# Two modulated attention-and-MLP layers followed by two gated differential-attention layers

A Trainium2 kernel in Tile, and a series of changes to it. Each change is traced through the code, then its result is given.

The kernel keeps a residual `x` of four 128-token tiles in SBUF and runs two `first_layer` passes (grouped-query and latent attention, band pooling, MLP), then the second layers, which write the 256-token output. Weights stream in one fixed list, `_order()`, through five `raw` slots. Projection and MLP weights are split into high and low parts for three-product matmuls, while most modulation weights are taken raw by `mod_acc` and summed on `V`, `S` and `G`. Python generators in `Sides` interleave the order in which code is emitted, and `tick`, `drain` and `until` decide what is emitted before what. Tracked tile dependencies order the engines, and pools with a fixed number of slots per tag bound how far the work runs ahead.

## The inputs

The reference program's inputs, by name, type and shape:

~~~text
x: float32 [1, 256, 1024]
c: float32 [1, 1024]
ctx: float32 [1, 256, 1024]
c_ctx: float32 [1024]
w_mod: float32 [2, 1024, 6144]
b_mod: float32 [2, 6144]
g_norm1: float32 [2, 1024]
g_norm2: float32 [2, 1024]
w_in: float32 [2, 1024, 1312]
g_q_gqa: float32 [2, 64]
g_k_gqa: float32 [2, 64]
g_cq: float32 [2, 256]
g_ckv: float32 [2, 128]
w_uq: float32 [2, 256, 576]
w_ukv: float32 [2, 128, 768]
g_q_mla: float32 [2, 96]
g_k_mla: float32 [2, 96]
w_pool: float32 [2, 4, 64, 64]
ls_pool: float32 [2, 256]
w_out: float32 [2, 1024, 1024]
w_mlp1: float32 [2, 1024, 4096]
w_mlp2: float32 [2, 4096, 1024]
positions_2: int32 [1, 256]
norm_g_2: float32 [2, 1024]
w_in_2: float32 [2, 1024, 10256]
q_norm_g_2: float32 [2, 64]
k_norm_g_2: float32 [2, 64]
lambda_qk_2: float32 [2, 4, 64]
attn_norm_g_2: float32 [2, 128]
w_out_a_2: float32 [2, 1024, 1024]
conv_w_2: float32 [2, 4, 1024]
conv_b_2: float32 [2, 1024]
igate_b_2: float32 [2, 8]
fgate_b_2: float32 [2, 8]
mlstm_norm_g_2: float32 [2, 128]
w_out_b_2: float32 [2, 1024, 1024]
w_o_2: float32 [2, 1024, 1024]
~~~

## The kernel

This version passes the check below. Parts that the changes do not touch are left out, as marked.

~~~python
import math
from contextlib import ExitStack, contextmanager
import concourse.bass as bass
import concourse.tile as tile
from concourse import mybir
from concourse._compat import with_exitstack
F32 = mybir.dt.float32
F32R = mybir.dt.float32r
I32 = mybir.dt.int32
AF = mybir.ActivationFunctionType
ALU = mybir.AluOpType
AX = mybir.AxisListType
P = 128
D = 1024
KD = 8
EPS = 1e-6
NEG = -1e30
SPL = [0, 1024, 2048, 3072, 4096, 5120, 6144, 6152, 6160, 7184, 8208, 9232]
WINDOWS = (2, 4, 8, 16)
QPERM = (0, 3, 1, 4, 2, 5)
def _units():
    u = []
# ... lines 23 to 56 left out
_UNITS, _TOTAL = _units()
# ... lines 58 to 60 left out
_BQK = (6, 7)
_CK = [("c", 8), ("cc", 8)]
# ... lines 63 to 66 left out
_COL, _NCOL = {}, 0
# ... lines 68 to 70 left out
_RK = [("gq", 64), ("gk", 64), ("gqm", 96), ("gkm", 96), ("qn", 64), ("kn", 64), ("lam", 256)]
_ROW, _NROW = {}, 0
# ... lines 73 to 75 left out
_KC = [("ident", 128), ("mask", 128), ("maskT", 128), ("rope", 192), ("inv", 32)]
_CON, _NCON = {}, 0
# ... lines 78 to 80 left out
class Sides:
    def __init__(self):
        self.live = []
    def spawn(self, gen, delay=0):
        h = {"gen": gen, "wait": delay, "done": False}
        self.live.append(h)
        return h
    def _step(self, h):
        try:
            h["wait"] = next(h["gen"]) or 1
        except StopIteration:
            h["done"] = True
            self.live.remove(h)
    def tick(self, n=1):
        for _ in range(n):
            for h in list(self.live):
                if h["done"]:
                    continue
                h["wait"] -= 1
                if h["wait"] <= 0:
                    self._step(h)
    def drain(self, *hs):
        n = 0
        while any(not h["done"] for h in hs):
            self.tick()
            n += 1
            assert n < 5000, "sides that never end"
def until(*hs):
    while any(not h["done"] for h in hs):
        yield 1
def _order():
    def mod(i, *ss, fs=(0, 1)):
        r = []
        for s in ss:
            for f in fs:
                for q in range(4):
                    r += [("raw", ("mod", i, t, f, q), 1) for t in (s if isinstance(s, tuple) else (s,))]
        return r
    def mix(ws, raws, start=0, every=1):
        res = []
        raws = list(raws)
        for n, w in enumerate(ws):
            res.append(w)
            if n >= start and (n - start) % every == 0 and raws:
                res += raws[:2]
                raws = raws[2:]
        return res + raws
    def inw(i):
        return [("w", ("in", i, g, h), 4) for g in range(3) for h in range(2)]
    def up(i):
        return [("w", ("ukv", i), 1), ("w", ("uq", i), 2)]
    def outw(i):
        return [("w", ("out", i, a, h), 4) for a in range(2) for h in range(2)]
    def mlp(i):
        r = []
        for q in range(4):
            r += [("w", ("m1", i, q * 4 + f), 8) for f in range(4)]
            r += [("w", ("m2", i, q, a, h), 4) for a in range(2) for h in range(2)]
        return r
    w0 = inw(0)
    o = mod(0, (1, 0), fs=(0,)) + w0[:1] + mod(0, (1, 0), fs=(1,))
    o += mix(w0[1:], mod(0, 2), 1) + up(0) + [("raw", ("pool", 0), 1)] + mod(0, 3)
    o += mix(outw(0), mod(0, 4)) + mix(mlp(0), mod(0, 5) + mod(1, 0, 1, 3, 4), 0)
    o += mix(inw(1), mod(1, 2), 1) + up(1) + [("raw", ("pool", 1), 1)] + outw(1) + mix(mlp(1), mod(1, 5), 0)
    for i in range(2):
        def a2(*gs):
            return [("w", ("in2", i, g, h), 4) for g in gs for h in range(2)]
# ... lines 148 to 155 left out
def tile_kernel(ctx: ExitStack, tc: tile.TileContext, wp, xall, cols_d, rows_d, brow_d, con_d, band_d, pos_d, out):
    nc = tc.nc
    V, S, G, T = nc.vector, nc.scalar, nc.gpsimd, nc.tensor
    RAW, RING, LAG = 5, 4, 250
    const = ctx.enter_context(tc.tile_pool(name="const", bufs=1))
    xp = ctx.enter_context(tc.tile_pool(name="xp", bufs=1))
    rawp = ctx.enter_context(tc.tile_pool(name="rawp", bufs=RAW))
    hlp = ctx.enter_context(tc.tile_pool(name="hlp", bufs=RING))
    bigp = ctx.enter_context(tc.tile_pool(name="bigp", bufs=10))
    up = ctx.enter_context(tc.tile_pool(name="up", bufs=4))
    tmpp = ctx.enter_context(tc.tile_pool(name="tmpp", bufs=3))
    rowp = ctx.enter_context(tc.tile_pool(name="rowp", bufs=3))
    smp = ctx.enter_context(tc.tile_pool(name="smp", bufs=12))
    ps_a = ctx.enter_context(tc.tile_pool(name="ps_a", bufs=4, space=bass.MemoryType.PSUM))
    ps_w = ctx.enter_context(tc.tile_pool(name="ps_w", bufs=3, space=bass.MemoryType.PSUM))
    ps_m = ctx.enter_context(tc.tile_pool(name="ps_m", bufs=1, space=bass.MemoryType.PSUM))
    uid = [0]
    def nm(s):
        uid[0] += 1
        return f"{s}_{uid[0]}"
    def acc_ps():
        return ps_a.tile([P, 512], F32, tag="acc", name=nm("acc"))
    def md_ps():
        return ps_m.tile([P, 512], F32, tag="md", name=nm("md"))
    def wk_ps():
        return ps_w.tile([P, 512], F32, tag="wk", name=nm("wk"))
    def big(cols_=2048, dt=F32, n="big"):
        return bigp.tile([P, cols_], dt, tag="big", name=nm(n))
    def ut(cols_=512, n="u"):
        return up.tile([P, cols_], F32, tag="u", name=nm(n))
    def tmp(cols_=512, dt=F32, n="tmp"):
        return tmpp.tile([P, cols_], dt, tag="tmp", name=nm(n))
    def et(n="e"):
        return tmpp.tile([P, 512], F32, tag="e", name=nm(n))
    def ptt(n="pt"):
        return tmpp.tile([P, 512], F32, tag="pt", name=nm(n))
    def row4(n="row", dt=F32):
        return rowp.tile([P, 1024], dt, tag="row", name=nm(n))
    def sm(cols_, n="sm"):
        return smp.tile([P, cols_], F32, tag="sm", name=nm(n))
    @contextmanager
    def later(n):
        p = tc.cur_priority
        tc.cur_priority = p + n
        yield
        tc.cur_priority -= n
    sides = Sides()
    spawn, tick, drain = sides.spawn, sides.tick, sides.drain
    con = const.tile([P, _NCON], F32, name="con")
    cols = const.tile([P, _NCOL], F32, name="cols")
    x = xp.tile([P, 4, D], F32, name="x")
# ... lines 207 to 211 left out
    def load_rows(i):
        rowt[0] = const.tile([P, _NROW], F32, tag="rows", name=nm("rows"))
        nc.sync.dma_start(rowt[0], rows_d[i])
    def cn(key, n):
        return con[:, _CON[key]:_CON[key] + n]
    def col(key, n):
        return cols[:, _COL[key]:_COL[key] + n]
    def rw(key, n):
        return rowt[0][:, _ROW[key]:_ROW[key] + n]
    ident = cn("ident", 128)
    identr = const.tile([P, P], F32R, name="identr")
    maskr = const.tile([P, 2, P], F32R, name="maskr")
    ones = const.tile([P, P], F32, name="ones")
    G.memset(ones, 1.0)
    nhalf = const.tile([P, 16], F32, name="nhalf")
    G.memset(nhalf, -0.5)
    class Weights:
# ... lines 229 to 243 left out
        def pump_dma(self):
            while self.first < len(self.parts) and self.done[self.first]:
                self.first += 1
            while self.dma_at < min(len(self.parts), self.first + RAW):
                key, k, m, w, _ = self.parts[self.dma_at]
                off, n = _UNITS[key]
                t = rawp.tile([P, m * w], F32, tag="raw", name=nm("raw"))
# ... lines 251 to 253 left out
        def pump(self):
            self.pump_dma()
            while self.split_at < len(self.halves) and self.split_at - self.cons_at < RING:
# ... lines 257 to 260 left out
                h = hlp.tile([P, m * w], F32R, tag="wh", name=nm("wh"))
                l = hlp.tile([P, m * w], F32R, tag="wl", name=nm("wl"))
# ... lines 263 to 269 left out
        def wait_ready(self):
            n = 0
            while self.cons_at not in self.ready:
                self.pump()
                if self.cons_at not in self.ready:
                    yield 1
                    n += 1
                    assert n < 1000, self.parts[self.halves[self.cons_at]]
        def kt(self, key):
            if not self.cur:
                assert self.parts[self.halves[self.cons_at]][0] == key, (self.parts[self.halves[self.cons_at]], key)
                for _ in self.wait_ready():
                    tick()
                self.cur = list(self.ready.pop(self.cons_at))
            return self.cur.pop(0)
# ... lines 285 to 303 left out
        def release(self):
            self.cons_at += 1
            self.pump()
        def used(self):
            if not self.cur:
                self.cons_at += 1
                self.pump()
        def take(self, key, part):
            n = self.at[(key, part)]
            while n not in self.raw:
                self.pump()
                if n not in self.raw:
                    yield 1
            return self.raw[n]
        def finish(self, key, part):
            n = self.at[(key, part)]
            del self.raw[n]
            self.done[n] = True
            self.pump()
    W = Weights(_order())
    def split_into(h, l, src):
        S.copy(h, src)
        V.tensor_tensor(l, src, h.bitcast(F32), ALU.subtract)
    def scaled_split(h, l, src, sc):
        S.activation(h, src, AF.Copy, scale=sc)
        V.scalar_tensor_tensor(l, src, sc, h.bitcast(F32), ALU.mult, ALU.subtract)
    def mm3(ps, a, b, start, stop):
        T.matmul(ps, a[0], b[1], start=start, stop=False)
        T.matmul(ps, a[0], b[0], start=False, stop=False)
        T.matmul(ps, a[1], b[0], start=False, stop=stop)
    def rsqrt(ms, n, tag="sm"):
        r = sm(n, "rs")
        if n <= 6:
            G.tensor_tensor(r, ms, nhalf[:, 0:n], ALU.pow)
            return r
        t = sm(n, "rt")
        V.tensor_scalar(r.bitcast(I32), ms.bitcast(I32), 1, None, ALU.logical_shift_right)
        V.tensor_scalar(r.bitcast(I32), r.bitcast(I32), -1.0, 1597463007.0, ALU.mult, ALU.add)
        for _ in range(3):
            V.tensor_tensor(t, ms, r, ALU.mult)
            V.scalar_tensor_tensor(t, t, -0.5, r, ALU.mult, ALU.mult)
            V.scalar_tensor_tensor(r, t, 1.5, r, ALU.add, ALU.mult)
        return r
    def rsqrt_mean(ss, n, d):
        m = sm(n, "ms")
        V.tensor_scalar(m, ss, 1.0 / d, EPS, ALU.mult, ALU.add)
        return rsqrt(m, n)
    def sumsq(dst, src):
        junk = tmp(src.shape[-1], n="junk")
        S.activation(junk, src, AF.Square, accum_out=dst)
    def group_ss(dst, src, ng):
        n = src.shape[-1]
        sq = tmp(n, n="sq")
        G.tensor_tensor(sq, src, src, ALU.mult)
        V.tensor_reduce(dst, sq.rearrange("p (g d) -> p g d", g=ng), AX.X, ALU.add)
    def hl_tiles(ntok, n, ks=KD):
        per = 2048 // ntok
        made = {}
        def view(k):
            b = k // per
            if b not in made:
                made[b] = (big(2048, F32R, n + "h"), big(2048, F32R, n + "l"))
            j = k % per
            return made[b][0][:, j * ntok:(j + 1) * ntok], made[b][1][:, j * ntok:(j + 1) * ntok]
        return view
    def group(lhs, tiles, keys, nk, ncols, evac):
        accs = [acc_ps() for _ in tiles]
        total = len(keys) * nk
        k = 0
        for key in keys:
            for _ in range(nk):
                w = W.kt(key)
                h, l = lhs(k)
                for a, t in zip(accs, tiles):
                    mm3(a[:, 0:ncols], (h[:, t:t + P], l[:, t:t + P]), w, k == 0, k == total - 1)
                W.used()
                k += 1
                tick()
        for j, a in enumerate(accs):
            evac(j, a)
    def group_by_sets(lhs, sets, keys, nk, ncols, evac, before=None):
        ws = W.hold(keys, nk)
        for s, tiles in enumerate(sets):
# ... lines 387 to 399 left out
    def pair(v, a=2):
        return v.rearrange("p (a d) -> p a d", a=a)
# ... lines 402 to 410 left out
    cboth = const.tile([P, 8, 2], F32, name="cboth")
    modc = [[const.tile([P, 4, 8], F32, name=f"modc{i}{s}") for s in range(2)] for i in range(2)]
    def mod_pe(i, ss, f):
        pss = [wk_ps() for _ in ss]
        for q in range(4):
            for ps, s in zip(pss, ss):
                raw = yield from W.take(("mod", i, s, f, q), 0)
                for kk in range(2):
                    k = 2 * q + kk
                    T.matmul(ps[0:2, :], cboth[:, k, :], raw[:, kk * 512:(kk + 1) * 512], start=k == 0, stop=k == 7)
                W.finish(("mod", i, s, f, q), 0)
                yield 1
        for ps, s in zip(pss, ss):
            j = {0: 0, 1: 1, 3: 2, 4: 3}[s]
            b = _COL[("bmod", i)] + 8 * s + 4 * f
            row = tmp(512, n="mrow")
            S.copy(row[0:2, :], ps[0:2, :])
            pc = wk_ps()
            for ft in range(4):
                T.transpose(pc[:, 2 * ft:2 * ft + 2], row[0:2, ft * P:(ft + 1) * P], ident[0:2, 0:2])
            for st in range(2):
                V.tensor_tensor(modc[i][st][:, j, 4 * f:4 * f + 4], pc[:, 0:8].rearrange("p (f s) -> p f s", s=2)[:, :, st],
                                cols[:, b:b + 4], ALU.add)
        yield 1
    def mod_acc(i, s, f, streams, first=None):
        accs = {st: smp.tile([P, 512], F32, tag="macc", name=nm("macc"), bufs=2) for st in streams}
        for q in range(4):
            src = yield from W.take(("mod", i, s, f, q), 0)
            with later(LAG):
                for kk in range(2):
                    k = 2 * q + kk
                    v = src[:, kk * 512:(kk + 1) * 512]
                    for n, st in enumerate(streams):
                        c, acc = cboth[:, k, st:st + 1], accs[st]
                        prev = first if k == 0 else acc
                        if n == len(streams) - 1:
                            if prev is None:
                                S.activation(acc, v, AF.Copy, scale=c)
                            else:
                                S.activation(v, v, AF.Copy, scale=c)
                                G.tensor_tensor(acc, v, prev, ALU.add)
                        elif prev is None:
                            V.tensor_scalar(acc, v, c, None, ALU.mult)
                        else:
                            V.scalar_tensor_tensor(acc, v, c, prev, ALU.mult, ALU.add)
            W.finish(("mod", i, s, f, q), 0)
            yield 1
        return accs
    def mod_cols(i, s, f, streams, wait=4):
        accs = yield from mod_acc(i, s, f, streams)
        def reduce():
            j = {0: 0, 1: 1, 3: 2, 4: 3}[s]
            b = _COL[("bmod", i)] + 8 * s + 4 * f
            for st in streams:
                ps = md_ps()
                for ft in range(4):
                    T.matmul(ps[:, 2 * ft:2 * ft + 2], accs[st][:, ft * P:(ft + 1) * P], ones[:, 0:2], start=True, stop=True)
                V.tensor_tensor(modc[i][st][:, j, 4 * f:4 * f + 4], ps[:, 0:8].rearrange("p (f s) -> p f s", s=2)[:, :, 0],
                                cols[:, b:b + 4], ALU.add)
            yield 1
        reductions.append(spawn(reduce(), wait))
    def mod_gate(i, s, streams, res, wait=4):
        for f in range(2):
            b0 = smp.tile([P, 512], F32, tag="b0", name=nm("b0"), bufs=1)
            G.memset(b0, 0.0)
            c0 = (s // 3) * D + f * 512
            nc.sync.dma_start(b0[0:1, :], brow_d[i:i + 1, c0:c0 + 512])
            accs = yield from mod_acc(i, s, f, streams, b0)
            def reduce(f, accs):
                for st in streams:
                    if f == 0:
                        res[st] = row4("gate")
                    ps = md_ps()
                    T.matmul(ps, ones, accs[st], start=True, stop=True)
                    S.copy(res[st][:, f * 512:(f + 1) * 512], ps)
                yield 1
            reductions.append(spawn(reduce(f, accs), wait))
    def mod_both(i, s, streams):
        for f in range(2):
            yield from mod_cols(i, s, f, streams)
    reductions = []
    def reduced():
        yield from until(*reductions)
        reductions.clear()
    def mod_scale(i, st, j, gkey):
        a = smp.tile([P, 8], F32, tag="ma", name=nm("ma"), bufs=4)
        V.scalar_tensor_tensor(a, modc[i][st][:, j, :], 1.0, col((gkey, i), 8), ALU.add, ALU.mult)
        return a
    rope_c = cn("rope", 192).rearrange("p (t c) -> p t c", t=2)
    def normalised(t, r=None):
# ... lines 501 to 511 left out
        return res
    def modulated(dst, off, w, src, a, b, flip=False):
        f = tmp(w, n="f")
        if flip:
# ... lines 516 to 521 left out
    def norm_T(base, dst, off, a, b, after=()):
        yield from until(*after)
        xs = [normalised(base), normalised(base + 1)]
        yield 1
        for k in range(KD):
            ps = wk_ps()
            for j in range(2):
                T.transpose(ps[:, j * P:(j + 1) * P], xs[j][k // 4][:, (k % 4) * P:(k % 4 + 1) * P], ident)
            modulated(dst(k), off, 256, ps[:, 0:256], a[:, k:k + 1], b[:, k:k + 1], k % 2 == 1)
            if k % 2:
                yield 1
    def first_layer(i, hT, late):
        last = i == 1
        load_rows(i)
        qs = const.tile([P, 2, 2, 2, 64], F32, tag="tab", name=nm("tab"))
        gq8 = const.tile([P, 64], F32, tag="gq8", name=nm("gq8"))
        gqm = const.tile([P, 96], F32, tag="gqm", name=nm("gqm"))
        mt = const.tile([P, 2, 2, 32], F32, tag="mt", name=nm("mt"))
        krs = const.tile([P, 4, 33], F32, tag="krs", name=nm("krs"))
        V.tensor_scalar(gq8, rw("gq", 64), 0.125, None, ALU.mult)
        V.tensor_scalar(gqm, rw("gqm", 96), 96.0 ** -0.5, None, ALU.mult)
        for t in range(2):
# ... lines 544 to 553 left out
            G.tensor_copy(mt[:, t, 1, 16:32], sg)
        tall = [0, 1, 2, 3]
        tq = [2, 3] if last else tall
        streams = ((2, 0),) if last else ((0, 1), (2, 0))
        gate1 = {}
        h_gate1 = spawn(mod_gate(i, 2, (0,) if last else (0, 1), gate1), 4)
        A = big(2048, F32, "A")
        kT = A[:, 0:512]
        vg = A[:, 512:1024].rearrange("p (t c) -> p t c", t=4)
        pin = A[:, 1024:2048].rearrange("p (t c) -> p t c", t=4)
        vm = big(1536, F32, "vm").rearrange("p (t c) -> p t c", t=4)
        cqr = big(2048, F32R, "cqr")
        cqh, cql = (cqr[:, a * 1024:(a + 1) * 1024].rearrange("p (k t) -> p k t", k=2) for a in range(2))
        ckr = row4("ckr", F32R)
        ckh, ckl = ckr[:, 0:512], ckr[:, 512:1024]
        Bq = big(1536, F32, "Bq").rearrange("p (h t) -> p h t", h=3)
        def chain_kv(us):
            n = len(us)
            ss = sm(4 * n, "ssk")
            s3 = ss.rearrange("p (t c) -> p t c", t=n)
            for j, u in enumerate(us):
                sq = tmp(416, n="sq")
                G.tensor_tensor(sq[:, 0:128], u[:, 0:128], u[:, 0:128], ALU.mult)
                V.tensor_reduce(s3[:, j, 0:2], pair(sq[:, 0:128]), AX.X, ALU.add)
                sumsq(s3[:, j, 2:3], u[:, 256:384])
# ... lines 579 to 599 left out
            for j, u in enumerate(us):
                pt = wk_ps()
                T.transpose(pt[:, 0:P], u[:, 0:128], ident)
                T.transpose(pt[:, P:2 * P], u[:, 256:384], ident)
                V.tensor_copy(kT[:, j * P:(j + 1) * P], pt[:, 0:P])
                scaled_split(ckh[:, j * P:(j + 1) * P], ckl[:, j * P:(j + 1) * P], pt[:, P:2 * P], gk)
                yield 1
        def chain_q(us):
            n = len(us)
            ss = sm(6 * n, "ssq")
            for j, u in enumerate(us):
                group_ss(ss[:, 6 * j:6 * j + 6], u[:, 0:384], 6)
            yield 1
            r = rsqrt_mean(ss, 6 * n, 64)
            for j, u in enumerate(us):
                u3 = u[:, 0:384].rearrange("p (g d) -> p g d", g=6)
                V.tensor_tensor(u3, u3, r[:, 6 * j:6 * j + 6].unsqueeze(2).to_broadcast([P, 6, 64]), ALU.mult)
                if tq[j] >= 2:
                    rope_tok(u3, u3, 6, 32, pair(qs[:, tq[j] - 2, 0, 0, :]), pair(qs[:, tq[j] - 2, 0, 1, :]))
                else:
                    G.tensor_tensor(u3, u3, gq8.unsqueeze(1).to_broadcast([P, 6, 64]), ALU.mult)
                yield 1
            for j, u in enumerate(us):
                pt = wk_ps()
                for h in range(3):
                    T.transpose(pt[:, h * P:(h + 1) * P], u[:, h * P:(h + 1) * P], ident)
                t = tq[j]
                S.copy(Bq[:, :, t * P:(t + 1) * P], pt[:, 0:384].rearrange("p (h t) -> p h t", h=3))
                yield 1
        def chain_cq(us):
            n = len(us)
            ss = sm(n, "ssc")
            for j, u in enumerate(us):
                sumsq(ss[:, j:j + 1], u[:, 0:256])
            r = rsqrt_mean(ss, n, 256)
            for j, u in enumerate(us):
                V.tensor_scalar(u[:, 0:256], u[:, 0:256], r[:, j:j + 1], None, ALU.mult)
            yield 1
            for j, u in enumerate(us):
                t = tq[j]
                pt = wk_ps()
                for k in range(2):
                    T.transpose(pt[:, k * P:(k + 1) * P], u[:, k * P:(k + 1) * P], ident)
                for k in range(2):
                    scaled_split(cqh[:, k, t * P:(t + 1) * P], cql[:, k, t * P:(t + 1) * P], pt[:, k * P:(k + 1) * P],
                                 col(("gcq", i), 2)[:, k:k + 1])
                yield 1
        chains = []
        def in_group(g, tiles, ncols, chain, make, parts):
            us = []
            def ev(j, ps):
                u = make()
                for view, c0, c1 in parts:
                    S.copy(view(tiles[j]), ps[:, c0:c1])
                S.copy(u, ps[:, 0:u.shape[-1]])
                us.append(u)
            keys = [("in", i, g, 0), ("in", i, g, 1)]
            if g == 0 and last:
                group_by_sets(hT, [[0, P], [2 * P, 3 * P]], keys, 4, ncols, ev, lambda s: drain(hs1[s]))
            else:
                group(hT, [t * P for t in tiles], keys, 4, ncols, ev)
            chains.append(spawn(chain(us)))
        in_group(0, tall, 416, chain_kv, lambda: ut(416, "uin"), [(lambda t: vg[:, t, :], 128, 256)])
        free = [et, et, et, ptt]
        in_group(1, tq, 448, chain_q, lambda: free.pop()("uin")[:, 0:384], [(lambda t: pin[:, t, 0:64], 384, 448)])
        drain(chains[0])
        in_group(2, tq, 448, chain_cq, lambda: ut(256, "uin"), [(lambda t: pin[:, t, 64:256], 256, 448)])
        drain(chains[0])
        kmb, qmb = ([big(2048, F32, n) for _ in range(2)] for n in ("km", "qm"))
        kmT, qmT = ([v[:, 0:1536].rearrange("p (h t) -> p h t", h=3) for v in two] for two in (kmb, qmb))
        wkv = W.kt(("ukv", i))
        uks = []
        for t in tall:
            pk, pv = acc_ps(), acc_ps()
            lt = (ckh[:, t * P:(t + 1) * P], ckl[:, t * P:(t + 1) * P])
            mm3(pk[:, 0:384], lt, (wkv[0][:, 0:384], wkv[1][:, 0:384]), True, True)
            mm3(pv[:, 0:384], lt, (wkv[0][:, 384:768], wkv[1][:, 384:768]), True, True)
            u = (kmb + qmb)[t][:, 1536:1920]
            S.copy(u, pk[:, 0:384])
            uks.append(u)
            S.copy(vm[:, t, :], pv[:, 0:384])
        W.used()
        def chain_km():
            ss = sm(24, "ssm")
            for j, u in enumerate(uks):
                group_ss(ss[:, 6 * j:6 * j + 6], u, 6)
                V.tensor_scalar(ss[:, 6 * j:6 * j + 6], ss[:, 6 * j:6 * j + 6], krs[:, j, 32:33], None, ALU.add)
                yield 1
            r = rsqrt_mean(ss, 24, 96)
            yield 2
            for j, u in enumerate(uks):
                u3 = u.rearrange("p (g d) -> p g d", g=6)
                V.tensor_tensor(u3, u3, r[:, 6 * j:6 * j + 6].unsqueeze(2).to_broadcast([P, 6, 64]), ALU.mult)
                kk = []
                for g2 in range(2):
                    ktok = tmp(288, n="ktok").rearrange("p (g d) -> p g d", g=3)
                    G.tensor_tensor(ktok[:, :, 64:96], krs[:, j, 0:32].unsqueeze(1).to_broadcast([P, 3, 32]),
                                    r[:, 6 * j + 3 * g2:6 * j + 3 * g2 + 3].unsqueeze(2).to_broadcast([P, 3, 32]), ALU.mult)
                    V.tensor_tensor(ktok[:, :, 0:64], u3[:, 3 * g2:3 * g2 + 3, :],
                                    rw("gkm", 96)[:, 0:64].unsqueeze(1).to_broadcast([P, 3, 64]), ALU.mult)
                    kk.append(ktok)
                yield 2
                for g2 in range(2):
                    pt = wk_ps()
                    for h in range(3):
                        T.transpose(pt[0:96, h * P:(h + 1) * P], kk[g2][:, h, :], ident)
                    S.copy(kmT[g2][0:96, :, j * P:(j + 1) * P], pt[0:96, 0:384].rearrange("p (h t) -> p h t", h=3))
                yield 1
        h_km = spawn(chain_km())
        def chain_uq(some):
            us = []
            for t, g2, pq in some:
                u = ut(288, "uq")
                S.copy(u, pq[:, 0:288])
                us.append(u)
            ss = sm(6, "ssu")
            for j, u in enumerate(us):
                group_ss(ss[:, 3 * j:3 * j + 3], u, 3)
            yield 2
            r = rsqrt_mean(ss, 6, 96)
            yield 2
            for j, u in enumerate(us):
                t, g2, _ = some[j]
                u3 = u.rearrange("p (g d) -> p g d", g=3)
                V.tensor_tensor(u3, u3, r[:, 3 * j:3 * j + 3].unsqueeze(2).to_broadcast([P, 3, 96]), ALU.mult)
                G.tensor_tensor(u3, u3, gqm.unsqueeze(1).to_broadcast([P, 3, 96]), ALU.mult)
                if t >= 2:
                    rope_tok(u3[:, :, 64:96], u3[:, :, 64:96], 3, 16, pair(mt[:, t - 2, 0, :]), pair(mt[:, t - 2, 1, :]))
                yield 1
            yield 1
            for j, u in enumerate(us):
                t, g2, _ = some[j]
                u3 = u.rearrange("p (g d) -> p g d", g=3)
                pt = wk_ps()
                for h in range(3):
                    T.transpose(pt[0:96, h * P:(h + 1) * P], u3[:, h, :], ident)
                S.copy(qmT[g2][0:96, :, t * P:(t + 1) * P],
                                                 pt[0:96, 0:384].rearrange("p (h t) -> p h t", h=3))
                yield 1
        def latent_queries():
            yield from until(*chains)
            ws = []
            for k in range(2):
                yield from W.wait_ready()
                ws += W.ready.pop(W.cons_at)
                if len(ws) == 2:
                    break
                W.cons_at += 1
            made = []
            for t in tq:
                if len(made) > 1:
                    yield from until(made[-2])
                pend = []
                for g2 in range(2):
                    pq = acc_ps()
                    for k in range(2):
                        mm3(pq[:, 0:288], (cqh[:, k, t * P:(t + 1) * P], cql[:, k, t * P:(t + 1) * P]),
                            (ws[k][0][:, g2 * 288:(g2 + 1) * 288], ws[k][1][:, g2 * 288:(g2 + 1) * 288]), k == 0, k == 1)
                    pend.append((t, g2, pq))
                made.append(spawn(chain_uq(pend)))
                yield 4
            W.used()
            yield from until(*made)
        h_uq = spawn(latent_queries())
        def mods2():
            for s in (3, 4):
                yield from mod_both(0, s, (0, 1))
        mixT = hl_tiles(512, "mix")
        def attention(pairs):
            n = len(pairs)
            st_ = {}
            po = {}
            def stage_s(j):
# ... lines 773 to 775 left out
                for ps, q, k in zip(pss, pr["q"], pr["k"]):
                    T.matmul(ps[:, 0:w], q, k, start=True, stop=True)
                st_[j] = {"ps": pss}
            def stage_m(j):
# ... lines 780 to 794 left out
            def stage_t(j):
                pr, d = pairs[j], st_[j]
                nk = pr["nk"]
                d["PT"] = []
                for a, ev in enumerate(d["e"]):
                    if nk == 4 or a == 0:
                        pt, PT = acc_ps(), ptt("PT")
                    c0 = 0 if nk == 4 else 256 * a
                    for k in range(nk):
                        T.transpose(pt[:, c0 + k * P:c0 + (k + 1) * P], ev[:, k * P:(k + 1) * P], ident)
                    if nk == 4 or a == 1:
                        S.copy(PT, pt)
                    d["PT"].append(PT[:, c0:c0 + nk * P])
            def stage_v(j):
                pr, d = pairs[j], st_.pop(j)
                nk, base, qt = pr["nk"], pr["base"], pr["qt"]
                outs = []
                for m, part in pr["out"]:
                    key = (base, m // 2)
                    if key not in po:
                        po[key] = acc_ps()
                    c0 = 256 * (m % 2) + qt * P
                    outs.append(po[key][part * 64:part * 64 + 64, c0:c0 + P])
                for k in range(nk):
                    for a, o in enumerate(outs):
# ... lines 820 to 837 left out
        def head_pairs(base, st, m0, q, k, v):
            nk = 4 if st == 0 else 2
            res = []
            for ha in range(3):
                hs_ = (ha, ha + 3)
                for qt in range(2):
                    t0 = (base + qt) * P
                    res.append(dict(base=base, qt=qt, nk=nk, m0=m0, last=ha == 2 and qt == 1,
                                    q=[q(h, t0) for h in hs_], k=[k(h, nk * P) for h in hs_], v=[v(h) for h in hs_],
                                    out=[(h // 2, h % 2) for h in hs_]))
            return res
        def gqa_pairs(base, st):
            return head_pairs(base, st, 0,
                              lambda h, t0: Bq[64 * (h // 3):64 * (h // 3) + 64, QPERM.index(h) // 2, t0:t0 + P],
                              lambda h, w: kT[64 * (h // 3):64 * (h // 3) + 64, 0:w],
                              lambda h: (lambda k: vg[:, k, (h // 3) * 64:(h // 3 + 1) * 64]))
        def mla_pairs(base, st):
            return head_pairs(base, st, 3,
                              lambda h, t0: qmT[h // 3][0:96, h % 3, t0:t0 + P],
                              lambda h, w: kmT[h // 3][0:96, h % 3, 0:w],
                              lambda h: (lambda k: vm[:, k, h * 64:(h + 1) * 64]))
        items = []
        for base, st in streams:
            items += gqa_pairs(base, st)
        drain(spawn(attention(items)))
        drain(h_uq)
        def pooling():
            wpool = yield from W.take(("pool", i), 0)
            for kt in range(2):
                band = row4("band").rearrange("p (k w t) -> p k w t", k=2, w=2)
                nc.sync.dma_start(band, band_d[:, kt])
                yield 2
                for base, st in streams:
                    ps = wk_ps()
                    for g in range(2):
                        gi = 2 * kt + g
                        for k in range(2):
                            T.matmul(ps[g * 64:(g + 1) * 64, 0:256], pin[:, base + k, gi * 64:(gi + 1) * 64], band[:, k, g, :],
                                     start=k == 0, stop=k == 1)
                    y = tmp(256, n="poolT")
                    V.tensor_copy(y, ps[:, 0:256])
                    yield 2
                    ps2 = wk_ps()
                    for g in range(2):
                        T.matmul(ps2[g * 64:(g + 1) * 64, 0:256], wpool[g * 64:(g + 1) * 64, kt * 64:(kt + 1) * 64],
                                 y[g * 64:(g + 1) * 64, :], start=True, stop=True)
                    h, l = mixT(6 + kt)
                    b = base * P
                    scaled_split(h[:, b:b + 256], l[:, b:b + 256], ps2[:, 0:256], col(("lsp", i), 2)[:, kt:kt + 1])
                    yield 1
            W.finish(("pool", i), 0)
        items = []
        for base, st in streams:
            items += mla_pairs(base, st)
        h_att = spawn(attention(items))
        h_m = None if last else spawn(mods2(), 2)
        drain(h_gate1)
        h_pool = spawn(pooling())
        drain(h_att, h_pool)
        def resid(t, o, ps, gate):
            d = tmp(512, n="dx")
            V.tensor_tensor(d, ps, gate[0 if t >= 2 else 1][:, o * 512:(o + 1) * 512], ALU.mult)
            xs = x[:, t, o * 512:(o + 1) * 512]
            G.tensor_tensor(xs, xs, d, ALU.add)
        ntk = 256 if last else 512
        boff = 256 if last else 0
        outk = [[("out", i, o, h) for h in range(2)] for o in range(2)]
        group(mixT, [t * P for t in tq], outk[0], 4, 512, lambda j, ps: resid(tq[j], 0, ps, gate1))
        h2 = hl_tiles(ntk, "h2")
        hs = []
        def out_ev(j, ps):
            resid(tq[j], 1, ps, gate1)
            if j % 2:
                if j == 1 and not last:
                    drain(h_m)
                drain(*reductions)
                base, st = streams[j // 2]
                a2 = mod_scale(i, st, 3, "g2")
                hs.append(spawn(norm_T(base, h2, base * P - boff, a2, modc[i][st][:, 2, :], hs[-1:])))
        group_by_sets(mixT, [[t * P] for t in tq], outk[1], 4, 512, out_ev)
        gate2 = {}
        h_gate2 = spawn(mod_gate(i, 5, (0,) if last else (0, 1), gate2))
        if not last:
            def rest():
                yield from until(h_gate2)
                for s, sts in ((0, (0, 1)), (1, (0, 1)), (3, (0,)), (4, (0,))):
                    yield from mod_both(1, s, sts)
            h_rest.append(spawn(rest()))
        def hidden(f, a, ps):
            t = tmp(ntk, n="relu")
# ... lines 928 to 971 left out
                def m2_ev(j, ps):
                    resid(tq[j], o, ps, gate2)
                    if q == 3:
                        late(o, tq[j])
# ... lines 976 to 998 left out
    for f in range(2):
        drain(*([spawn(mod_cols(0, 1, 1, (0, 1), 1)), spawn(mod_pe(0, (0,), 1))] if f else [spawn(mod_pe(0, (1, 0), 0))]))
        drain(*reductions)
        for k in range(4 * f, 4 * f + 4):
            for base, st in ((0, 1), (2, 0)):
                if k % 4 == 0:
                    a1 = smp.tile([P, 4], F32, tag="ma4", name=nm("ma4"), bufs=4)
# ... lines 1006 to 1020 left out
    csn = const.tile([P, 2, 2, 32], F32, name="csn")
    def rotations():
        posi = const.tile([P, 2], I32, name="posi")
        nc.sync.dma_start(posi, pos_d)
        posf = const.tile([P, 2], F32, name="posf")
# ... lines 1026 to 1056 left out
    class Entry:
        def __init__(self, i):
            self.i = i
            self.hT = hl_tiles(256, "h")
            self.ss = smp.tile([P, 2, 2], F32, tag="sse", name=nm("sse"), bufs=2)
            self.hs = []
        def half(self, o):
# ... lines 1064 to 1075 left out
            self.hs.append(spawn(run(), 1))
        def view(self, k):
            if k % 4 == 0 or k == 0:
                drain(self.hs[k // 4])
            return self.hT(k)
        def rstd(self):
# ... lines 1082 to 1086 left out
            r = smp.tile([P, 2], F32, tag="rstd", name=nm("rstd"), bufs=2)
# ... lines 1088 to 1090 left out
    def late0(o, t):
        if o == 0 and t == 2:
            entry[0] = Entry(0)
        if t == 3:
            entry[0].half(o)
    first_layer(1, hT1, late0)
    rotations()
    def second_layer(i, ent, nxt):
        lam_init = 0.8 - 0.6 * math.exp(-0.3 * i)
        load_rows(i)
        tab = const.tile([P, 2, 2, 2, 64], F32, tag="tab", name=nm("tab"))
        qn8 = const.tile([P, 64], F32, tag="gq8", name=nm("qn8"))
        nlam = const.tile([P, 1], F32, tag="nlam", name=nm("nlam"))
        gang = const.tile([P, 2], F32, tag="gang", name=nm("gang"))
# ... lines 1105 to 1125 left out
        def rs(t):
            return state["r"][:, t:t + 1]
        def in2(g, evac):
            group(ent.view, tt, [("in2", i, g, 0), ("in2", i, g, 1)], 4, 512, evac)
# ... lines 1130 to 1152 left out
            def ev(t, ps):
                if t == 0 and "r" not in state:
                    state["r"] = ent.rstd()
                u = ut(512, "uqk")
                if t:
                    S.activation(u, ps, AF.Copy, scale=rs(t))
                else:
                    V.tensor_scalar(u, ps, rs(t), None, ALU.mult)
                us.append(u)
# ... lines 1162 to 1167 left out
        nmm = smp.tile([8, 256], F32, tag="nmm", name=nm("nmm"), bufs=1)
        ccol = smp.tile([P, 2, 2, 8], F32, tag="ccol", name=nm("ccol"), bufs=1)
# ... lines 1170 to 1190 left out
            def g8(n):
                used[0] += 1
                return gbuf[0:8, used[0] - 1, :]
# ... lines 1194 to 1236 left out
        rb = rowp.tile([P, 256], F32, tag="row", name=nm("rb"))
# ... lines 1238 to 1247 left out
        def ev_v(g):
            def f(t, ps):
                if t:
                    S.activation(vA[:, t, 512 * g:512 * g + 512], ps, AF.Copy, scale=rs(t))
                else:
                    V.tensor_scalar(vA[:, t, 512 * g:512 * g + 512], ps, rs(t), None, ALU.mult)
            return f
# ... lines 1255 to 1314 left out
        def att0():
            yield from until(qk[(0, 0)], qk[(1, 0)])
            yield from diff_attention(range(0, 4))
# ... lines 1318 to 1321 left out
        def att1():
            yield from until(h_att0, qk[(0, 1)], qk[(1, 1)])
            yield from diff_attention(range(4, 8))
# ... lines 1325 to 1328 left out
        def conv(ft, ps):
# ... lines 1330 to 1332 left out
            def run():
                cw = col(("cw", i), 32)
                y = smp.tile([P, 256], F32, tag="macc", name=nm("cy"), bufs=2)
# ... lines 1336 to 1355 left out
        def ev_vB(g):
            def f(t, ps):
                S.activation(vB[:, t, 512 * g:512 * g + 512], ps, AF.Copy, scale=rs(t))
            return f
# ... lines 1360 to 1362 left out
        def ev_silu(dst, g):
            def f(t, ps):
                th, z = tmp(512, n="th"), tmp(512, n="z")
                hv = smp.tile([P, 1], F32, tag="hr", name=nm("hr"), bufs=4)
# ... lines 1367 to 1371 left out
        def ev_tanh(dst, g):
            def f(t, ps):
                hv = smp.tile([P, 1], F32, tag="hr", name=nm("hr"), bufs=4)
                V.tensor_scalar(hv, rs(t), 0.5, None, ALU.mult)
                S.activation(dst[:, t, 512 * g:512 * g + 512], ps, AF.Tanh, scale=hv)
            return f
# ... lines 1378 to 1457 left out
        for g in range(2):
            in2(14 + g, ev_silu(gb_, g))
            def ev_bo(t, ps):
                th = tmp(512, n="thb")
                hv = smp.tile([P, 1], F32, tag="hr", name=nm("hr"), bufs=4)
# ... lines 1463 to 1490 left out
            def ev_a(t, ps):
                v_ = tga[:, t, o * 512:(o + 1) * 512]
                V.scalar_tensor_tensor(v_, v_, 1.0, ps, ALU.add, ALU.mult)
            group(oT, tt, [("oa", i, o, 0), ("oa", i, o, 1)], 4, 512, ev_a)
            def ev_b(t, ps):
                v_ = tgb[:, t, o * 512:(o + 1) * 512]
                a_ = tga[:, t, o * 512:(o + 1) * 512]
                V.scalar_tensor_tensor(v_, v_, 1.0, ps, ALU.add, ALU.mult)
                V.tensor_tensor(a_, a_, v_, ALU.add)
            group(bT, tt, [("ob", i, o, 0), ("ob", i, o, 1)], 4, 512, ev_b)
            hu[o] = spawn(u_half(o), 1)
        def u_view(k):
            if k % 4 == 0:
                drain(hu[k // 4])
            return uT(k)
        ent2 = None
        for o in range(2):
            def ev_o(t, ps):
                xs = xl[t][:, o * 512:(o + 1) * 512]
                V.tensor_tensor(xs, ps, xs, ALU.add)
                if nxt is None:
                    nc.sync.dma_start(out[0, t * P:(t + 1) * P, o * 512:(o + 1) * 512], xs)
# ... lines 1513 to 1524 left out
    def put(key, v):
        off, n = _UNITS[key]
        wp[off:off + 128 * n].reshape(128, n)[...] = v.reshape(128, n)
    def kt(w):
        return w.reshape(-1, 128, w.shape[1]).transpose(1, 0, 2)
# ... lines 1530 to 1624 left out
def kernel(**inputs):
# ... lines 1626 to 1632 left out
    for n, a in enumerate(_pack({k: _np.asarray(v) for k, v in inputs.items()})):
        a = _np.ascontiguousarray(a)
        arrays[f"in_{n}_dram"] = a
        args.append(nc.dram_tensor(f"in_{n}_dram", a.shape, _mybir.dt.from_np(a.dtype), kind="ExternalInput").ap())
    args.append(nc.dram_tensor("out_0_dram", (1, 256, 1024), F32, kind="ExternalOutput").ap())
# ... lines 1638 to 1642 left out
~~~

## The check

Each version is built for the chip and then run in the instruction-level simulator with its race detector on. The run must end, and the outputs must be finite and agree with the reference within bounds. A version can fail by a data race (a PSUM bank conflict among them), a semaphore race, a deadlock, NaN or inf, wrong values, a read of memory that it has not written, or a refusal by the build. The simulator fills memory that was never written with NaN and refuses most reads of bytes that still belong to an earlier tile. Tile gives a tile its slot at its first write; tiles of one tag take their slots in the order in which the code first writes them, while other ready work may be reordered; a deadlock over slots is found when the kernel is built.

## Change 1, to the kernel above

~~~diff
--- before.py
+++ after.py
@@ -139,8 +139,8 @@
         return r
     w0 = inw(0)
     o = mod(0, (1, 0), fs=(0,)) + w0[:1] + mod(0, (1, 0), fs=(1,))
-    o += mix(w0[1:], mod(0, 2), 1) + up(0) + [("raw", ("pool", 0), 1)] + mod(0, 3)
-    o += mix(outw(0), mod(0, 4)) + mix(mlp(0), mod(0, 5) + mod(1, 0, 1, 3, 4), 0)
+    o += w0[1:] + up(0) + mod(0, 3, 4, 2) + [("raw", ("pool", 0), 1)]
+    o += outw(0) + mix(mlp(0), mod(0, 5) + mod(1, 0, 1, 3, 4), 0)
     o += mix(inw(1), mod(1, 2), 1) + up(1) + [("raw", ("pool", 1), 1)] + outw(1) + mix(mlp(1), mod(1, 5), 0)
     for i in range(2):
         def a2(*gs):
@@ -333,7 +333,7 @@
         T.matmul(ps, a[1], b[0], start=False, stop=stop)
     def rsqrt(ms, n, tag="sm"):
         r = sm(n, "rs")
-        if n <= 6:
+        if n <= 2:
             G.tensor_tensor(r, ms, nhalf[:, 0:n], ALU.pow)
             return r
         t = sm(n, "rt")
~~~

The change moves the layer-0 entries of `_order()`, so that the raws of `mod(0, 3, 4, 2)` follow `up(0)` unmixed, and lowers the `G` power limit in `rsqrt` from 6 to 2. Two things are to be checked: whether `h_gate1` and `mods2` can take their raws in the new order within `RAW` slots, and whether the added `rt` tiles fit the twelve `sm` slots.

`mod(0, 3, 4, 2)` lists eight raws each of parts 3, 4 and 2, then comes the pool raw. `up(0)` stands before them and `outw(0)` behind, so no weight used up to `drain(h_uq)` lies past one of these raws. `pump_dma` loads up to `self.first + RAW`, so the first raw of part 2 loads once part 4's second half is next. `mods2` is spawned by then, and `drain(h_gate1)` steps both.

The gate, spawned first, writes its two `macc` tiles ahead of those for part 4, `f` 1, after the `reduce` of `f` 0 returns both slots. Four raws of part 4 wait in four slots; the fifth is freed and refilled for the gate's four raws in turn. The gate's `reduce` also takes `md` first, so no wait closes on itself.

`chain_cq` (4 columns) and `chain_uq` (6) now take `rt`. It is written and last read in one call without a `yield`, and such a chain, when parked, keeps one `ss` or `rs`. `chain_km` and two `chain_uq` need 2 + 4 = 6 of twelve slots.

Verdict: it passes the check.

Result: the version passed the check.

## Change 2, to the kernel above

~~~diff
--- before.py
+++ after.py
@@ -733,11 +733,11 @@
                 pt = wk_ps()
                 for h in range(3):
                     T.transpose(pt[0:96, h * P:(h + 1) * P], u3[:, h, :], ident)
-                S.copy(qmT[g2][0:96, :, t * P:(t + 1) * P],
+                (S.copy if j else V.tensor_copy)(qmT[g2][0:96, :, t * P:(t + 1) * P],
                                                  pt[0:96, 0:384].rearrange("p (h t) -> p h t", h=3))
                 yield 1
         def latent_queries():
-            yield from until(*chains)
+            yield from until(*chains, h_km)
             ws = []
             for k in range(2):
                 yield from W.wait_ready()
~~~

The change evacuates the first `qmT` transpose of each `chain_uq` with `V.tensor_copy` instead of `S.copy`, and makes `latent_queries` wait for `h_km` too. Two things are to be checked: whether the later start leaves the `acc` and `u` tiles of `latent_queries` free of a circular wait with `attention`, and whether `V.tensor_copy` writes the same part of `qmT` from a finished `pt`.

`latent_queries` writes two `acc` tiles per `t`, and the first step of the spawned `chain_uq` copies both out with `S.copy(u, pq[:, 0:288])` into two `u` tiles. `until(made[-2])` lets only two chains run, so they use 2 × 2 = 4 `u` slots. An older chain's last readers are already emitted and need only a `wk` tile that is copied in the same step. `chain_km` needs nothing from `latent_queries`, so the start is reached.

In `attention`, `pt` is filled and copied within one `stage_t`, and heads 0 to 5 give `m // 2` two values, so two `po` fill per base. Two `pq` fit beside them in four `acc` slots. A later `pt` waits only for the two copies, which use nothing of `attention`, so no circle forms.

`some` holds `(t, 0)` and `(t, 1)`, so `j` 0 is `qmT[0]`. Three transposes fill `pt[0:96, 0:384]`, and the copy, tracked behind them, has the same source and destination on `V`. The Trainium skill's page "PSUM — Partial Sum Buffer" lets VectorE read PSUM. `drain(h_uq)` precedes `mla_pairs`, the reader.

Verdict: it passes the check.

Result: the version passed the check.

## Change 3, to the kernel above

This one passes the check and is taken as given; a later change starts from it.

~~~diff
--- before.py
+++ after.py
@@ -432,7 +432,7 @@
                 V.tensor_tensor(modc[i][st][:, j, 4 * f:4 * f + 4], pc[:, 0:8].rearrange("p (f s) -> p f s", s=2)[:, :, st],
                                 cols[:, b:b + 4], ALU.add)
         yield 1
-    def mod_acc(i, s, f, streams, first=None):
+    def mod_acc(i, s, f, streams, first=None, split=True):
         accs = {st: smp.tile([P, 512], F32, tag="macc", name=nm("macc"), bufs=2) for st in streams}
         for q in range(4):
             src = yield from W.take(("mod", i, s, f, q), 0)
@@ -469,13 +469,13 @@
                                 cols[:, b:b + 4], ALU.add)
             yield 1
         reductions.append(spawn(reduce(), wait))
-    def mod_gate(i, s, streams, res, wait=4):
+    def mod_gate(i, s, streams, res, wait=4, split=True):
         for f in range(2):
             b0 = smp.tile([P, 512], F32, tag="b0", name=nm("b0"), bufs=1)
             G.memset(b0, 0.0)
             c0 = (s // 3) * D + f * 512
             nc.sync.dma_start(b0[0:1, :], brow_d[i:i + 1, c0:c0 + 512])
-            accs = yield from mod_acc(i, s, f, streams, b0)
+            accs = yield from mod_acc(i, s, f, streams, b0, split)
             def reduce(f, accs):
                 for st in streams:
                     if f == 0:
@@ -556,7 +556,7 @@
         tq = [2, 3] if last else tall
         streams = ((2, 0),) if last else ((0, 1), (2, 0))
         gate1 = {}
-        h_gate1 = spawn(mod_gate(i, 2, (0,) if last else (0, 1), gate1), 4)
+        h_gate1 = spawn(mod_gate(i, 2, (0,) if last else (0, 1), gate1, split=False), 4)
         A = big(2048, F32, "A")
         kT = A[:, 0:512]
         vg = A[:, 512:1024].rearrange("p (t c) -> p t c", t=4)
~~~

## Change 4, on top of change 3

~~~diff
--- before.py
+++ after.py
@@ -333,7 +333,7 @@
         T.matmul(ps, a[1], b[0], start=False, stop=stop)
     def rsqrt(ms, n, tag="sm"):
         r = sm(n, "rs")
-        if n <= 6:
+        if n <= 2:
             G.tensor_tensor(r, ms, nhalf[:, 0:n], ALU.pow)
             return r
         t = sm(n, "rt")
@@ -443,7 +443,7 @@
                     for n, st in enumerate(streams):
                         c, acc = cboth[:, k, st:st + 1], accs[st]
                         prev = first if k == 0 else acc
-                        if n == len(streams) - 1:
+                        if n == len(streams) - 1 or not split:
                             if prev is None:
                                 S.activation(acc, v, AF.Copy, scale=c)
                             else:
@@ -572,6 +572,7 @@
             ss = sm(4 * n, "ssk")
             s3 = ss.rearrange("p (t c) -> p t c", t=n)
             for j, u in enumerate(us):
+                G.tensor_copy(vg[:, j, :], u[:, 128:256])
                 sq = tmp(416, n="sq")
                 G.tensor_tensor(sq[:, 0:128], u[:, 0:128], u[:, 0:128], ALU.mult)
                 V.tensor_reduce(s3[:, j, 0:2], pair(sq[:, 0:128]), AX.X, ALU.add)
@@ -608,6 +609,7 @@
             n = len(us)
             ss = sm(6 * n, "ssq")
             for j, u in enumerate(us):
+                G.tensor_copy(pin[:, tq[j], 0:64], u[:, 384:448])
                 group_ss(ss[:, 6 * j:6 * j + 6], u[:, 0:384], 6)
             yield 1
             r = rsqrt_mean(ss, 6 * n, 64)
@@ -630,6 +632,7 @@
             n = len(us)
             ss = sm(n, "ssc")
             for j, u in enumerate(us):
+                G.tensor_copy(pin[:, tq[j], 64:256], u[:, 256:448])
                 sumsq(ss[:, j:j + 1], u[:, 0:256])
             r = rsqrt_mean(ss, n, 256)
             for j, u in enumerate(us):
@@ -645,13 +648,13 @@
                                  col(("gcq", i), 2)[:, k:k + 1])
                 yield 1
         chains = []
-        def in_group(g, tiles, ncols, chain, make, parts):
+        def in_group(g, tiles, ncols, chain):
             us = []
             def ev(j, ps):
-                u = make()
-                for view, c0, c1 in parts:
-                    S.copy(view(tiles[j]), ps[:, c0:c1])
-                S.copy(u, ps[:, 0:u.shape[-1]])
+                if j == 0:
+                    drain(*chains)
+                u = ut(ncols, "uin")
+                S.copy(u, ps[:, 0:ncols])
                 us.append(u)
             keys = [("in", i, g, 0), ("in", i, g, 1)]
             if g == 0 and last:
@@ -659,14 +662,12 @@
             else:
                 group(hT, [t * P for t in tiles], keys, 4, ncols, ev)
             chains.append(spawn(chain(us)))
-        in_group(0, tall, 416, chain_kv, lambda: ut(416, "uin"), [(lambda t: vg[:, t, :], 128, 256)])
-        free = [et, et, et, ptt]
-        in_group(1, tq, 448, chain_q, lambda: free.pop()("uin")[:, 0:384], [(lambda t: pin[:, t, 0:64], 384, 448)])
-        drain(chains[0])
-        in_group(2, tq, 448, chain_cq, lambda: ut(256, "uin"), [(lambda t: pin[:, t, 64:256], 256, 448)])
-        drain(chains[0])
-        kmb, qmb = ([big(2048, F32, n) for _ in range(2)] for n in ("km", "qm"))
-        kmT, qmT = ([v[:, 0:1536].rearrange("p (h t) -> p h t", h=3) for v in two] for two in (kmb, qmb))
+        in_group(0, tall, 416, chain_kv)
+        in_group(1, tq, 448, chain_q)
+        in_group(2, tq, 448, chain_cq)
+        drain(*chains[:2])
+        kmT = [big(1536, F32, "km").rearrange("p (h t) -> p h t", h=3) for _ in range(2)]
+        qmT = [big(1536, F32, "qm").rearrange("p (h t) -> p h t", h=3) for _ in range(2)]
         wkv = W.kt(("ukv", i))
         uks = []
         for t in tall:
@@ -674,7 +675,9 @@
             lt = (ckh[:, t * P:(t + 1) * P], ckl[:, t * P:(t + 1) * P])
             mm3(pk[:, 0:384], lt, (wkv[0][:, 0:384], wkv[1][:, 0:384]), True, True)
             mm3(pv[:, 0:384], lt, (wkv[0][:, 384:768], wkv[1][:, 384:768]), True, True)
-            u = (kmb + qmb)[t][:, 1536:1920]
+            if t == 0:
+                drain(*chains)
+            u = ut(384, "ukv")
             S.copy(u, pk[:, 0:384])
             uks.append(u)
             S.copy(vm[:, t, :], pv[:, 0:384])
@@ -686,7 +689,7 @@
                 V.tensor_scalar(ss[:, 6 * j:6 * j + 6], ss[:, 6 * j:6 * j + 6], krs[:, j, 32:33], None, ALU.add)
                 yield 1
             r = rsqrt_mean(ss, 24, 96)
-            yield 2
+            yield 1
             for j, u in enumerate(uks):
                 u3 = u.rearrange("p (g d) -> p g d", g=6)
                 V.tensor_tensor(u3, u3, r[:, 6 * j:6 * j + 6].unsqueeze(2).to_broadcast([P, 6, 64]), ALU.mult)
@@ -698,12 +701,13 @@
                     V.tensor_tensor(ktok[:, :, 0:64], u3[:, 3 * g2:3 * g2 + 3, :],
                                     rw("gkm", 96)[:, 0:64].unsqueeze(1).to_broadcast([P, 3, 64]), ALU.mult)
                     kk.append(ktok)
-                yield 2
+                yield 1
                 for g2 in range(2):
                     pt = wk_ps()
                     for h in range(3):
                         T.transpose(pt[0:96, h * P:(h + 1) * P], kk[g2][:, h, :], ident)
-                    S.copy(kmT[g2][0:96, :, j * P:(j + 1) * P], pt[0:96, 0:384].rearrange("p (h t) -> p h t", h=3))
+                    S.copy(kmT[g2][0:96, :, j * P:(j + 1) * P],
+                                                      pt[0:96, 0:384].rearrange("p (h t) -> p h t", h=3))
                 yield 1
         h_km = spawn(chain_km())
         def chain_uq(some):
@@ -737,7 +741,7 @@
                                                  pt[0:96, 0:384].rearrange("p (h t) -> p h t", h=3))
                 yield 1
         def latent_queries():
-            yield from until(*chains)
+            yield from until(*chains, h_km)
             ws = []
             for k in range(2):
                 yield from W.wait_ready()
~~~

The change sends all streams of an unsplit `mod_acc` down the `S.activation` branch, keeps projections (whose `vg` and `pin` parts `G` copies onward) and `ukv` rows in `ut` tiles, and lowers the `rsqrt` limit. Two things are to be checked: whether `v` still holds the raw weights when each stream of `h_gate1` reads it, and whether the added drains free the four `u` slots before each new first write.

`h_gate1` in layer 0 runs `mod_acc` with streams (0, 1), `first=b0` and `split=False`, so `prev` is never None and both streams take the `else` branch. For stream 0, `S.activation(v, v, AF.Copy, scale=c)` writes `v` in place as raw·c0, and `G` adds it to `accs[0]`. For stream 1 the same line reads that `v` and leaves raw·c0·c1. Tracked dependencies order the two, so there is no race: `accs[1]` holds `b0` plus the sum of raw·c0·c1 where raw·c1 belongs.

`reduce` puts that into `gate1[1]`, which `resid` uses for tiles 0 and 1. In layer 1, `nk` is 4 for stream 0, so the queries of tiles 2 and 3 attend to the spoiled tiles, and their rows feed `late0` and the output. The values are finite and wrong.

The `u` slots hold. A group makes at most four `ut` tiles, and `drain(*chains)` at `j == 0` and at `t == 0` emits every earlier reader first. `until(*chains, h_km)` does so for `chain_uq`.

Verdict: it gives wrong values.

Result: the version gave wrong values.

~~~text
output 0 (1, 256, 1024): relative error 1.283e+00 (under 2e-2 is asked for); farthest at (0, 166, 72): -73.53060913085938 for 51.330623626708984
~~~

## Change 5, to the kernel above

~~~diff
--- before.py
+++ after.py
@@ -333,7 +333,7 @@
         T.matmul(ps, a[1], b[0], start=False, stop=stop)
     def rsqrt(ms, n, tag="sm"):
         r = sm(n, "rs")
-        if n <= 6:
+        if n <= 2:
             G.tensor_tensor(r, ms, nhalf[:, 0:n], ALU.pow)
             return r
         t = sm(n, "rt")
@@ -432,7 +432,7 @@
                 V.tensor_tensor(modc[i][st][:, j, 4 * f:4 * f + 4], pc[:, 0:8].rearrange("p (f s) -> p f s", s=2)[:, :, st],
                                 cols[:, b:b + 4], ALU.add)
         yield 1
-    def mod_acc(i, s, f, streams, first=None):
+    def mod_acc(i, s, f, streams, first=None, split=True):
         accs = {st: smp.tile([P, 512], F32, tag="macc", name=nm("macc"), bufs=2) for st in streams}
         for q in range(4):
             src = yield from W.take(("mod", i, s, f, q), 0)
~~~

The change lowers the limit for the `G` power path in `rsqrt` from 6 to 2 columns and gives `mod_acc` a `split` parameter with default True. Two things are to be checked: whether the `rt` tiles that calls with 3 to 6 columns now take fit the twelve `sm` slots beside the live `ss` and `rs` tiles, and whether the shift-and-Newton path is accurate for those calls.

`chain_cq` calls `rsqrt_mean` with 4 columns in layer 0 and `chain_uq` with 6, so both now take `t = sm(n, "rt")`. `ss` is last read into `m`; `m` and `t` are written and last read in one call that has no `yield`; only `r` outlives it. Such a chain parked at a `yield` therefore holds one tile, and the running one at most four. `until(made[-2])` allows two `chain_uq`; with `chain_km` that makes 2 + 4 = 6 of twelve slots, and no reader of `t` waits for a later tile.

`m` includes `EPS`, so the shifted bits belong to a positive float. The guess from 1597463007 is off by up to 3.4 %. The Trainium skill's page "VectorE: DVE Perf Modes" says that integers are computed in fp32, exact below 2^24; that rounding moves the guess by about 2e-5. Each of three rounds forms r·(1.5 − 0.5·ms·r²) and takes an error e to 1.5e²: 1.8e-3, 4.7e-6, then below fp32 rounding. `split` is read by no line of `mod_acc`, which emits the same instructions.

Verdict: it passes the check.

Result: the version passed the check.
